# HGRN gate projection moved into the attention phase as filler work, with the HGRN norm gain folded into w_out and the first V weights loaded earlier

A Trainium2 kernel in Tile, reviewed for correctness before it was run.

## The reference

~~~python
import jax, jax.numpy as jnp
from jax import lax
import numpy as np
D_MODEL = 1024
BATCH = 1
SEQ = 2048
DEPTH = 1
CHUNK = 64
Q_BLOCK = 128
NORM_EPS = 1e-6
MASK_VALUE = -1e30
TINY = 1e-30
MIX_WIDTH = D_MODEL
HGRN_HEADS = 4
HGRN_WIDTH = MIX_WIDTH // 4
HGRN_KEY_DIM = HGRN_WIDTH // HGRN_HEADS
HGRN_VAL_DIM = HGRN_WIDTH // HGRN_HEADS
POOL_WINDOWS = (2, 4, 8, 16)
POOL_GROUPS = len(POOL_WINDOWS)
POOL_WIDTH = MIX_WIDTH // 4
POOL_GROUP_DIM = POOL_WIDTH // POOL_GROUPS
FOX_HEADS = 8
FOX_WIDTH = MIX_WIDTH // 2
FOX_HEAD_DIM = FOX_WIDTH // FOX_HEADS
IN_WIDTHS = (HGRN_WIDTH, HGRN_WIDTH, HGRN_WIDTH, HGRN_WIDTH,
             POOL_WIDTH, POOL_WIDTH,
             FOX_WIDTH, FOX_WIDTH, FOX_WIDTH, FOX_WIDTH, FOX_HEADS)
IN_WIDTH = int(sum(IN_WIDTHS))
IN_SPLIT_POINTS = tuple(int(v) for v in np.cumsum(IN_WIDTHS)[:-1])
kernel_name = "hybrid_hgrn2_pool_fox_stream_encoder"
def _rmsnorm(x, g):
    xf = x.astype(jnp.float32)
    y = xf * lax.rsqrt(jnp.mean(xf * xf, axis=-1, keepdims=True) + NORM_EPS)
    return (y * g.astype(jnp.float32)).astype(x.dtype)
def _hgrn2_chunkwise(q, k, v, log_f):
    B, T, H, dk = q.shape
    dv = v.shape[-1]
    n = T // CHUNK
    def to_chunks(a):
        return a.astype(jnp.float32).reshape(B, n, CHUNK, H, a.shape[-1]).transpose(1, 0, 3, 2, 4)
    qc, kc, vc, gc = to_chunks(q), to_chunks(k), to_chunks(v), to_chunks(log_f)
    pos = jnp.arange(CHUNK)
    causal = (pos[:, None] >= pos[None, :])[:, :, None]
    causal_f = causal.astype(jnp.float32)
    def step(S, inp):
        qi, ki, vi, gi = inp
        b = jnp.cumsum(gi, axis=2)
        diff = b[:, :, :, None, :] - b[:, :, None, :, :]
        decay = jnp.exp(jnp.where(causal, diff, 0.0)) * causal_f
        attn = jnp.einsum('bhtd,bhsd,bhtsd->bhts', qi, ki, decay)
        o = (jnp.einsum('bhts,bhsv->bhtv', attn, vi)
             + jnp.einsum('bhtd,bhdv->bhtv', qi * jnp.exp(b), S))
        b_last = b[:, :, -1, :]
        S = (jnp.exp(b_last)[..., None] * S
             + jnp.einsum('bhsd,bhsv->bhdv', ki * jnp.exp(b_last[:, :, None, :] - b), vi))
        return S, o
    S0 = jnp.zeros((B, H, dk, dv), jnp.float32)
    _, o = lax.scan(step, S0, (qc, kc, vc, gc))
    return o.transpose(1, 0, 3, 2, 4).reshape(B, T, H, dv)
def _multiscale_pool(u):
    B, T, _ = u.shape
    uf = u.astype(jnp.float32).reshape(B, T, POOL_GROUPS, POOL_GROUP_DIM)
    cs = jnp.pad(jnp.cumsum(uf, axis=1), ((0, 0), (1, 0), (0, 0), (0, 0)))
    t = jnp.arange(T, dtype=jnp.float32)
    outs = []
    for g, w in enumerate(POOL_WINDOWS):
        c = cs[:, :, g]
        upper = c[:, 1:]
        lower = jnp.pad(c[:, :T + 1 - w], ((0, 0), (w - 1, 0), (0, 0)))
        count = jnp.minimum(t + 1.0, float(w))[None, :, None]
        outs.append((upper - lower) / count - uf[:, :, g])
    return jnp.stack(outs, axis=2)
def _forgetting_attention(q, k, v, log_f):
    B, T, H, D = q.shape
    c = jnp.cumsum(log_f, axis=1).transpose(0, 2, 1)
    scale = D ** -0.5
    outs = []
    for i in range(T // Q_BLOCK):
        q0, q1 = i * Q_BLOCK, (i + 1) * Q_BLOCK
        s = jnp.einsum('bqhd,bkhd->bhqk', q[:, q0:q1], k[:, :q1]).astype(jnp.float32) * scale
        mask = (q0 + jnp.arange(Q_BLOCK))[:, None] >= jnp.arange(q1)[None, :]
        bias = jnp.where(mask, c[:, :, q0:q1, None] - c[:, :, None, :q1], 0.0)
        p = jax.nn.softmax(jnp.where(mask, s + bias, MASK_VALUE), axis=-1)
        outs.append(jnp.einsum('bhqk,bkhd->bqhd', p.astype(v.dtype), v[:, :q1]))
    return jnp.concatenate(outs, axis=1)
def setup_inputs(seed: int = 0) -> dict:
    key = jax.random.key(seed)
    ks = jax.random.split(key, 11)
    f32 = jnp.float32
    x = jax.random.normal(ks[0], (BATCH, SEQ, D_MODEL), f32)
    lower_bounds = jax.random.normal(ks[1], (DEPTH, HGRN_WIDTH), f32)
    pre_norm_g = 1.0 + 0.05 * jax.random.normal(ks[2], (DEPTH, D_MODEL), f32)
    w_in = jax.random.normal(ks[3], (DEPTH, D_MODEL, IN_WIDTH), f32) * D_MODEL ** -0.5
    hgrn_norm_g = 1.0 + 0.05 * jax.random.normal(ks[4], (DEPTH, HGRN_WIDTH), f32)
    fox_f_bias = jax.random.uniform(ks[5], (DEPTH, FOX_HEADS), f32, minval=1.0, maxval=4.0)
    pool_w = jax.random.normal(ks[6], (DEPTH, POOL_GROUPS, POOL_GROUP_DIM, POOL_GROUP_DIM), f32) * POOL_GROUP_DIM ** -0.5
    pool_scale = jax.random.uniform(ks[7], (DEPTH, POOL_WIDTH), f32, minval=0.5, maxval=1.5)
    w_out = jax.random.normal(ks[8], (DEPTH, MIX_WIDTH, D_MODEL), f32) * MIX_WIDTH ** -0.5
    post_norm_g = 1.0 + 0.05 * jax.random.normal(ks[9], (DEPTH, D_MODEL), f32)
    return {"x": x, "lower_bounds": lower_bounds, "pre_norm_g": pre_norm_g, "w_in": w_in,
            "hgrn_norm_g": hgrn_norm_g, "fox_f_bias": fox_f_bias, "pool_w": pool_w,
            "pool_scale": pool_scale, "w_out": w_out, "post_norm_g": post_norm_g}
def reference(x, lower_bounds, pre_norm_g, w_in, hgrn_norm_g, fox_f_bias, pool_w, pool_scale, w_out, post_norm_g):
    B, T, _ = x.shape
    p = jax.nn.softmax(lower_bounds.astype(jnp.float32), axis=0)
    lbs = jnp.cumsum(p, axis=0) - p[0]
    for l in range(DEPTH):
        h = _rmsnorm(x, pre_norm_g[l])
        proj = jnp.einsum('btd,de->bte', h, w_in[l])
        q_a, f_a, i_a, g_a, u_b, g_b, q_c, k_c, v_c, g_c, f_c = jnp.split(proj, IN_SPLIT_POINTS, axis=-1)
        lb = lbs[l]
        z = f_a.astype(jnp.float32)
        f_gate = lb + (1.0 - lb) * jax.nn.sigmoid(z)
        log_f_a = jnp.log(jnp.maximum(f_gate, TINY))
        k_a = (1.0 - lb) * jax.nn.sigmoid(-z)
        hshape = (B, T, HGRN_HEADS, HGRN_KEY_DIM)
        o_a = _hgrn2_chunkwise(jax.nn.silu(q_a).reshape(hshape), k_a.reshape(hshape),
                               i_a.reshape(B, T, HGRN_HEADS, HGRN_VAL_DIM), log_f_a.reshape(hshape))
        o_a = _rmsnorm(o_a, hgrn_norm_g[l].reshape(HGRN_HEADS, HGRN_VAL_DIM)).reshape(B, T, HGRN_WIDTH)
        o_a = o_a.astype(x.dtype) * jax.nn.silu(g_a)
        pooled = _multiscale_pool(u_b)
        o_b = jnp.einsum('btgc,gcd->btgd', pooled, pool_w[l].astype(jnp.float32)).reshape(B, T, POOL_WIDTH)
        o_b = (o_b * pool_scale[l].astype(jnp.float32)).astype(x.dtype) * jax.nn.silu(g_b)
        log_f_c = jax.nn.log_sigmoid((f_c + fox_f_bias[l]).astype(jnp.float32))
        fshape = (B, T, FOX_HEADS, FOX_HEAD_DIM)
        o_c = _forgetting_attention(q_c.reshape(fshape), k_c.reshape(fshape), v_c.reshape(fshape), log_f_c)
        o_c = o_c.reshape(B, T, FOX_WIDTH).astype(x.dtype) * jax.nn.silu(g_c)
        mixed = jnp.concatenate([o_a, o_b, o_c], axis=-1)
        y = jnp.einsum('bte,ed->btd', mixed, w_out[l])
        x = x + _rmsnorm(y, post_norm_g[l])
    return x
_drawn_inputs = setup_inputs
def setup_inputs(seed=0):
    import zlib
    import numpy as np
    out = dict(_drawn_inputs(seed))
    spreads = {}
    factors = {}
    for name, (base, spread) in spreads.items():
        noise = np.random.default_rng([zlib.crc32(name.encode()), seed]).standard_normal(out[name].shape)
        drawn = base * np.exp(spread * noise) if base else spread * noise
        out[name] = __import__('jax').numpy.asarray(drawn.astype(out[name].dtype))
    for name, factor in factors.items():
        out[name] = (out[name] * factor).astype(out[name].dtype)
    return out
~~~

## The kernel before

This version passed the check below.

Parts that the change does not touch are left out, as marked.

~~~python
import math
from contextlib import ExitStack
import concourse.bass as bass
import concourse.tile as tile
from concourse import mybir
from concourse.bass import ds, ts
from concourse.masks import make_identity
from concourse._compat import with_exitstack
F16 = mybir.dt.float16
BF16 = mybir.dt.bfloat16
F32 = mybir.dt.float32
I32 = mybir.dt.int32
I8 = mybir.dt.int8
AF = mybir.ActivationFunctionType
ALU = mybir.AluOpType
AX = mybir.AxisListType
PSUM = bass.MemoryType.PSUM
T = 2048
D = 1024
P = 128
NT = T // P
KC = D // P
GT = 512
NG = T // GT
EPS = 1e-6
TINY = 1e-30
SW = 256.0
SH = 16.0
INV = 1.0 / (SW * SH)
SM = 16.0
SV = 16.0
LEVELS = (64, 32, 16, 8, 4, 2)
WK = 2
NQ = 4
LEAD = 6
MTL = 3
BANKS = dict(mx=3, st=2, o=1, ty=2)
TAIL = (("ty", "ty"), ("st", "st"), ("mx", "mx"), ("mx", "o", "ty"))
GATE = 8
LAG = 4
GCPRE = 8
RATE = 0.45
POOL_LV = (64, 32, 16, 8, 4, 2)
LOGP = math.log(256.0)
NEG = -1e30
QA, FA, IA, GA, UB, GB, QC, KCOL, VC, GC, FC = (
    0, 256, 512, 768, 1024, 1280, 1536, 2048, 2560, 3072, 3584)
@with_exitstack
def kernel_body(
    ctx: ExitStack,
    tc: tile.TileContext,
    x, lower_bounds, pre_norm_g, w_in, hgrn_norm_g, fox_f_bias,
    pool_w, pool_scale, w_out, post_norm_g,
    out,
):
    nc = tc.nc
    V, S, G, PE = nc.vector, nc.scalar, nc.gpsimd, nc.tensor
# ... lines 58 to 61 left out
    cp = ctx.enter_context(tc.tile_pool(name="cp", bufs=1))
    spool = ctx.enter_context(tc.tile_pool(name="spool", bufs=3))
    S.preload_act_table_set("natural_log_exp_and_others")
    idf = cp.tile([P, P], F32, tag="idf", name="idf")
    make_identity(nc, idf)
    cneg = cp.tile([P, 8], F32, tag="cneg", name="cneg")
    G.memset(cneg, -0.5)
    g256 = cp.tile([P, KC], F32, tag="g256", name="g256")
    nc.scalar.dma_start(g256, pre_norm_g.rearrange("o (k p) -> p (o k)", p=P), allow_slow_non_contiguous=True)
    V.tensor_scalar(g256, g256, SW, None, op0=ALU.mult)
    fcs = cp.tile([P, NT, 8], F32, tag="fcs", name="fcs")
    chi = cp.tile([P, P], F16, tag="chi", name="chi")
    clo = cp.tile([P, P], F16, tag="clo", name="clo")
    biasg = cp.tile([P, NG, P], F32, tag="biasg", name="biasg")
    cref8 = cp.tile([P, NG, 8], F32, tag="cref8", name="cref8")
    qh_d = tc.dram_tile([4, P, T], F16, name="qh_d")
    ql_d = tc.dram_tile([4, P, T], F16, name="ql_d")
    kh_d = tc.dram_tile([4, P, T], F16, name="kh_d")
    kl_d = tc.dram_tile([4, P, T], F16, name="kl_d")
    na_d = tc.dram_tile([T, 256], F32, name="na_d")
    gc_d = tc.dram_tile([T, 512], F32, name="gc_d")
    c_d = tc.dram_tile([4, 8, T], F16, name="c_d")
    mh_d = tc.dram_tile([T, 6 * P], F16, name="mh_d")
    ml_d = tc.dram_tile([T, 6 * P], F16, name="ml_d")
    bh_d = tc.dram_tile([NT, P, 2, P], F16, name="bh_d")
    bl_d = tc.dram_tile([NT, P, 2, P], F16, name="bl_d")
    state = {"step": 0}
    phA = ExitStack()
    hpool = ctx.enter_context(tc.tile_pool(name="hpool", bufs=1, reuse_waits="tile"))
    wpool = phA.enter_context(tc.tile_pool(name="wpool", bufs=3, reuse_waits="tile"))
    phP = ExitStack()
    psA = phP.enter_context(tc.tile_pool(name="psA", bufs=1, space=PSUM, reuse_waits="tile"))
    def big(i, name):
        return hpool.tile([P, KC, T // 2], F16, tag=f"big{i}", name=name)
# ... lines 96 to 99 left out
    def pj(name):
        return psA.tile([P, 512], F32, tag="pj", name=name, bufs=2)
    def pm(name):
        return psA.tile([P, 512], F32, tag="pm", name=name, bufs=6)
    ordered = [True]
    def sp(ins):
        if ordered[0]:
            tc.keep_in_program_order(ins)
        return ins
    def w_parts(segs, name, pool=None, hi_eng=None, stage=None, extra=0):
        n = sum(w for _, w in segs)
        pool = pool or wpool
        wh = pool.tile([P, KC, n + extra], F16, tag="wh", name=f"wh_{name}")
        wl = pool.tile([P, KC, n + extra], F16, tag="wl", name=f"wl_{name}")
        staged = {}
        def load(q):
            if stage:
                st = stage(f"wst_{name}_{q}").rearrange("p (k n) -> p k n", k=WK)
            else:
                st = wpool.tile([P, WK, n], F32, tag="wst", name=f"wst_{name}_{q}", bufs=3)
            o = 0
            for c0, w in segs:
                sp(nc.sync.dma_start(st[:, :, o:o + w],
                                     win[q * WK * P:(q + 1) * WK * P, c0:c0 + w].rearrange("(k p) c -> p k c", p=P)))
                o += w
# ... lines 125 to 135 left out
        return (wh, wl), load, halves
    def load_w(segs, name, pool=None):
        w, load, halves = w_parts(segs, name, pool)
        for q in range(KC // WK):
            load(q)
            halves(q)
        return w
    def proj_cm(ps, w, c0, g):
        wh, wl = w
        hh, hl = h_at(g * GT, GT)
        i = 0
        for a, b in ((wh, hh), (wl, hh), (wh, hl)):
            for k in range(KC):
                PE.matmul(ps, a[:, k, c0:c0 + P], b[:, k, :], start=i == 0, stop=i == 3 * KC - 1)
                i += 1
    def proj_tm(ps, w, c0, n, t):
        wh, wl = w
        hh, hl = h_at(t * P, P)
# ... lines 154 to 160 left out
    def x_dma(xpool, t, tag="xt"):
        xt = (xpool if tag == "xt" else ap).tile([P, D], F32, tag=tag, name=f"xt{t}", bufs=2)
        sp(nc.sync.dma_start(xt, xf[t * P:(t + 1) * P, :]))
        xts[t] = xt
    def x_parts(xpool, t, tag="xt"):
# ... lines 166 to 168 left out
        ss = xpool.tile([P, 4], F32, tag="ss", name=f"ss{t}", bufs=2)
        xh = xpool.tile([P, D], F16, tag="xh", name=f"xh{t}", bufs=2)
        xl = xpool.tile([P, D], F16, tag="xl", name=f"xl{t}", bufs=2)
# ... lines 172 to 187 left out
    ap = xs.enter_context(tc.tile_pool(name="apool", bufs=2, side="right", reuse_waits="tile"))
# ... lines 189 to 194 left out
    def t512(tag, nm, bufs=2):
        return ap.tile([P, GT], F32, tag=tag, name=nm, bufs=bufs)
    def tmp(nm):
        return t512("tmp", nm, 4)
    def hgrn_f(g, ct, wf, bank=None):
# ... lines 200 to 237 left out
        el = ap.tile([P, 4], F32, tag="el", name=f"el{u}", bufs=2)
# ... lines 239 to 258 left out
    def hgrn_unit(g, ct, va):
# ... lines 260 to 262 left out
        at = ap.tile([P, 2, 4, P], F32, tag="at", name=f"at{u}", bufs=2)
# ... lines 264 to 277 left out
        for li, h in enumerate(LEVELS):
            X = t512("X", f"X{u}_{h}", 4)
            Z = Zs[zc[0] % NZ]
# ... lines 281 to 293 left out
            for hh in range(2):
                r = slice(64 * hh, 64 * hh + 64)
                V.tensor_tensor(Z[r, :, hh, :].rearrange("p t (n h) -> p t n h", h=h), X5[r, :, :, 1, :], qv[r, :, :, 1, :], op=ALU.mult)
            pl = pm(f"pl{u}_{h}")
            plv = pl.rearrange("p (t u c) -> p t u c", t=4, u=2)
            for tt in range(4):
                PE.matmul(plv[:, tt].rearrange("p u c -> p (u c)"), X[:, tt * P:(tt + 1) * P], Z[:, tt].rearrange("p u c -> p (u c)"),
                          start=tt == 0, stop=tt == 3, skip_group_check=True)
            nb = 64 // h
            for hh in range(2):
                dst = at[:, hh].rearrange("p t (n two h) -> p t n two h", two=2, h=h)[:, :, :, 1, :]
                V.copy_predicated(dst, masks[h].rearrange("p (n h) -> p n h", h=h).unsqueeze(1).to_broadcast([P, 4, nb, h]),
                                  plv[:, :, hh].rearrange("p t (n h) -> p t n h", h=h))
            if li == 1:
                pu = pm(f"pu{u}")
                for tt in range(4):
                    PE.matmul(pu[:, tt * P:(tt + 1) * P], khT[:, tt * P:(tt + 1) * P], va[:, tt, ct * P:(ct + 1) * P],
                              start=tt == 0, stop=tt == 3, skip_group_check=True)
                olds = []
                for tt in range(4):
                    old = Sst[ct][Scur[ct] % NS]
                    Scur[ct] += 1
                    new = Sst[ct][Scur[ct] % NS]
                    olds.append(old)
                    for hh in range(2):
                        r = slice(64 * hh, 64 * hh + 64)
                        V.scalar_tensor_tensor(new[r, r], old[r, r], f["el"][r, tt:tt + 1],
                                               pu[r, tt * P + 64 * hh:tt * P + 64 * hh + 64], op0=ALU.mult, op1=ALU.add)
            if li == 3:
                po = pm(f"po{u}")
                for tt in range(4):
                    PE.matmul(po[:, tt * P:(tt + 1) * P], f["qh"][:, tt * P:(tt + 1) * P], olds[tt], start=tt == 0, stop=False,
                              skip_group_check=True)
            if li % 2 == 1:
                yield "L"
        for tt in range(4):
            for hh in range(2):
                c = 64 * hh
                PE.matmul(po[:, tt * P + c:tt * P + c + 64], at[:, hh, tt, :], va[:, tt, ct * P + c:ct * P + c + 64],
                          start=False, stop=(tt == 3 and hh == 1), skip_group_check=True)
        sq = tmp(f"sq{u}")
        S.activation(sq, po, AF.Square, bias=0.0, scale=1.0)
        rs = ap.tile([P, 16], F32, tag="rs", name=f"rs{u}", bufs=2)
        V.tensor_reduce(rs[:, 0:8], sq.rearrange("p (u v) -> p u v", v=64), op=ALU.add, axis=AX.X)
        V.tensor_scalar(rs[:, 0:8], rs[:, 0:8], 1.0 / 64, EPS / (INV * INV), op0=ALU.mult, op1=ALU.add)
        G.tensor_tensor(rs[:, 8:16], rs[:, 0:8], cneg, op=ALU.pow)
        ma = t512("ma", f"ma{u}", 1)
        V.tensor_tensor(ma.rearrange("p (u v) -> p u v", v=64), po.rearrange("p (u v) -> p u v", v=64),
                        rs[:, 8:16].unsqueeze(2).to_broadcast([P, 8, 64]), op=ALU.mult)
        nc.sync.dma_start(na_d[g * GT:(g + 1) * GT, ct * P:(ct + 1) * P].rearrange("(t p) c -> p t c", p=P),
                          ma.rearrange("p (t c) -> p t c", t=4))
        yield "D"
    def split(pool, src, scale, nm, n=GT):
        hi = pool.tile([P, GT], F16, tag="sph", name=f"{nm}h")[:, :n]
        lo = pool.tile([P, GT], F16, tag="spl", name=f"{nm}l")[:, :n]
        S.activation(hi, src, AF.Copy, bias=0.0, scale=scale)
        if scale == 1.0:
            V.tensor_tensor(lo, src, hi, op=ALU.subtract)
        else:
            V.scalar_tensor_tensor(lo, src, scale, hi, op0=ALU.mult, op1=ALU.subtract)
        return hi, lo
    def store_cm(src, ct, g):
        for v, dst in zip(split(spool, src, 1.0, f"mb{ct}_{g}_"), (bh_d, bl_d)):
            nc.sync.dma_start(dst[4 * g:4 * g + 4, :, ct, :].rearrange("t p c -> p t c"),
                              v.rearrange("p (t c) -> p t c", t=4))
    def store_tm(src, slot, g):
        for v, dst in zip(split(spool, src, 1.0, f"mx{slot}_{g}_"), (mh_d, ml_d)):
            nc.sync.dma_start(dst[g * GT:(g + 1) * GT, slot * P:(slot + 1) * P].rearrange("(t p) c -> p t c", p=P),
                              v.rearrange("p (t c) -> p t c", t=4))
    def kq_chunk(nm, half, c, g, w, hd, ld):
        ps = pj(f"p{nm}{half}{c}{g}")
        proj_cm(ps, w, c * P, g)
        hi, lo = split(spool, ps, INV, f"{nm}{half}{c}{g}")
        ct = 2 * half + c
        nc.sync.dma_start(hd[ct, :, g * GT:(g + 1) * GT], hi)
        nc.sync.dma_start(ld[ct, :, g * GT:(g + 1) * GT], lo)
    def kq_blocks():
        todo = [("k", KCOL, 1, kh_d, kl_d), ("q", QC, 0, qh_d, ql_d), ("q", QC, 1, qh_d, ql_d)]
        ws = [load_w([(todo[0][1] + 256, 256)], "k1")]
        yield
        for n, (nm, base, half, hd, ld) in enumerate(todo):
            if n + 1 < len(todo):
                nx = todo[n + 1]
                ws.append(load_w([(nx[1] + 256 * nx[2], 256)], f"{nx[0]}{nx[2]}"))
            else:
                ws.append(load_w([(GA, 256)], "ga"))
            for c in range(2):
                for g in range(NG):
                    kq_chunk(nm, half, c, g, ws[n], hd, ld)
                    yield
        state["wga"] = ws[-1]
    xstk = ExitStack()
    gwp = xstk.enter_context(tc.tile_pool(name="gwp", bufs=1, side="right", reuse_waits="tile"))
    xpool = xstk.enter_context(tc.tile_pool(name="xpool", bufs=2, side="right", reuse_waits="tile"))
    units = [(g, ct) for g in range(NG) for ct in range(2)]
    def new_tokens(g):
        return ap.tile([P, 4, 256], F32, tag="va", name=f"va{g}", bufs=2)
    toks = {0: new_tokens(0)}
    x_dma(xpool, 0)
    wi, load, halves = w_parts([(IA, 256)], "i", hi_eng=G, stage=tmp, extra=8)
# ... lines 394 to 406 left out
    halves(1)
    sp(V.tensor_tensor(wfc, wfc, g256.unsqueeze(2).to_broadcast([P, KC, 8]), op=ALU.mult))
    sp(V.tensor_copy(wi[0][:, :, 256:264], wfc))
    sp(V.tensor_tensor(wi[1][:, :, 256:264], wfc, wi[0][:, :, 256:264], op=ALU.subtract))
    next(x1)
    halves(2)
# ... lines 413 to 437 left out
    lbt = ap.tile([P, 8], F32, tag="lbt", name="lbt", bufs=1)
    nc.sync.dma_start(lbt[:, 0:2], lower_bounds.rearrange("o (c p) -> p (o c)", p=P), allow_slow_non_contiguous=True)
    lb_e = ap.tile([P, 2], F32, tag="lb_e", name="lb_e", bufs=1)
    V.tensor_tensor(lb_e, lbt[:, 0:2], lbt[:, 0:2], op=ALU.subtract)
    S.activation(lb_e, lb_e, AF.Exp, bias=0.0, scale=1.0)
    lb_r = ap.tile([P, 2], F32, tag="lb_r", name="lb_r", bufs=1)
# ... lines 444 to 457 left out
    d0 = ap.tile([P, GT], F32, tag="d0", name="d0", bufs=1)
    G.memset(d0, 1.0)
    G.memset(d0.rearrange("p (n t) -> p n t", t=P)[:, :, 0:1], 0.0)
    odd = ap.tile([P, 2], F32, tag="odd", name="odd", bufs=1)
# ... lines 462 to 464 left out
    for h in LEVELS:
        m = ap.tile([P, 64], I8, tag=f"m{h}", name=f"m{h}", bufs=1)
# ... lines 467 to 473 left out
    mdiag = ap.tile([P, P], F32, tag="mdiag", name="mdiag", bufs=1)
# ... lines 475 to 479 left out
    idh = cp.tile([P, P], F16, tag="idh", name="idh")
    V.tensor_copy(idh, idf)
    idb = cp.tile([P, P], BF16, tag="idb", name="idb")
    V.tensor_copy(idb, idf)
    negq = cp.tile([P, P], BF16, tag="negq", name="negq")
# ... lines 485 to 487 left out
    negk = cp.tile([P, P], BF16, tag="negk", name="negk")
# ... lines 489 to 491 left out
    NS = 5
    Sst, Scur = [], [0, 0]
    for ct in range(2):
        Sst.append([])
        for i in range(NS):
            s0 = ap.tile([P, P], F32, tag=f"S{ct}_{i}", name=f"S{ct}_{i}", bufs=1)
            V.memset(s0, 0.0)
            Sst[ct].append(s0)
    NZ = 3
    Zs = []
    for i in range(NZ):
        z = ap.tile([P, 4, 2, 64], F32, tag=f"Z{i}", name=f"Z{i}", bufs=1)
# ... lines 504 to 589 left out
    vp = ctx.enter_context(tc.tile_pool(name="vp", bufs=1, side="right", reuse_waits="tile"))
    Vt = vp.tile([P, NT, 8, 130], F16, tag="Vt", name="Vt")
    G.memset(Vt[:, :, :, 64:65], SV)
    K2, KA = [None] * NG, [None] * NG
    for c in range(2):
        K2[c] = vp.tile([P, 8, GT], F16, tag=f"K2_{c}", name=f"K2_{c}")
        KA[c] = vp.tile([P, 8, GT], F16, tag=f"KA_{c}", name=f"KA_{c}")
    QMs, QQs, QBs = [], [], []
    for i in range(NQ):
        qm = vp.tile([P, GT], F16, tag=f"QM{i}", name=f"QM{i}")
        G.memset(qm[64:68], 256.0)
        G.memset(qm[64:66], 0.0)
        qb = vp.tile([P, GT], F16, tag=f"QB{i}", name=f"QB{i}")
# ... lines 603 to 605 left out
        QQs.append(vp.tile([P, GT], F16, tag=f"QQ{i}", name=f"QQ{i}"))
    bs = ExitStack()
    fp = bs.enter_context(tc.tile_pool(name="fpool", bufs=1, side="right", reuse_waits="tile"))
    def fgates():
        fb = fp.tile([P, 8], F32, tag="fb", name="fb")
        nc.sync.dma_start(fb, fox_f_bias[0:1, :].to_broadcast([P, 8]))
        iot = fp.tile([P, P], I32, tag="iot", name="iot")
        G.iota(iot, pattern=[[1, P]], base=P, channel_multiplier=-1)
        V.tensor_scalar(iot, iot, 7, None, op0=ALU.bitwise_and)
        dlt = fp.tile([P, P], F32, tag="dlt", name="dlt")
        V.tensor_scalar(dlt, iot, 0, None, op0=ALU.is_equal)
        A0 = fp.tile([P, P], F32, tag="A0", name="A0")
        G.affine_select(out=A0, in_=dlt, pattern=[[1, P]], compare_op=ALU.is_ge, fill=0.0, base=-8, channel_multiplier=-1)
        V.tensor_tensor(fcs, fcs, fb.unsqueeze(1).to_broadcast([P, NT, 8]), op=ALU.add)
        fz = fcs.rearrange("p n h -> p (n h)")
        ea = fp.tile([P, P], F32, tag="ea", name="ea")
        S.activation(ea, fz, AF.Abs, bias=0.0, scale=1.0)
        S.activation(ea, ea, AF.Exp, bias=0.0, scale=-1.0)
        S.activation(ea, ea, AF.Ln, bias=1.0, scale=1.0)
        V.scalar_tensor_tensor(ea, fz, 0.0, ea, op0=ALU.min, op1=ALU.subtract)
        c256 = fp.tile([P, P], F16, tag="c256", name="c256")
        G.memset(c256, 256.0)
        Bs, Ls = [], []
        for g in range(NG):
            Bg = fp.tile([P, P], F32, tag=f"B{g}", name=f"B{g}")
            G.affine_select(out=Bg, in_=dlt, pattern=[[0, P]], compare_op=ALU.is_ge, fill=0.0,
                            base=32 * g - 1, channel_multiplier=-1)
            Lg = fp.tile([P, P], F32, tag=f"L{g}", name=f"L{g}")
            V.tensor_tensor(Lg, A0, Bg, op=ALU.subtract)
            Bs.append(Bg)
            Ls.append(Lg)
        ones = fp.tile([P, P], F32, tag="ones", name="ones")
        G.memset(ones, 1.0)
# ... lines 639 to 641 left out
        lfT = fp.tile([P, P], F32, tag="lfT", name="lfT")
        V.tensor_copy(lfT, p1[:, :P])
        cw = fp.tile([P, P], F32, tag="cw", name="cw")
        V.tensor_tensor_scan(cw, ones, lfT, initial=0.0, op0=ALU.mult, op1=ALU.add)
        totb = fp.tile([P, P], F32, tag="totb", name="totb")
        V.tensor_scalar(totb, ones, cw[:, P - 1:P], None, op0=ALU.mult)
# ... lines 648 to 650 left out
        for g in range(NG):
            PE.matmul(pdl[:, g:g + 1], Ls[g], totb[:, 0:1], start=g == 0, stop=g == NG - 1, skip_group_check=True)
            PE.matmul(pcr[:, 8 * g:8 * g + 8], totb, Bs[g][:, 0:8], start=g == 0, stop=g == NG - 1, skip_group_check=True)
        dl = fp.tile([P, NG], F32, tag="dl", name="dl")
        V.tensor_copy(dl, pdl[:, :NG])
        V.tensor_scalar(cref8.rearrange("p g h -> p (g h)"), pcr[:, :32], 8.0, None, op0=ALU.mult)
        crs = []
        for g in range(NG):
            cr = fp.tile([P, P], F32, tag=f"crel{g}", name=f"crel{g}")
            V.tensor_scalar(cr, cw, dl[:, g:g + 1], None, op0=ALU.add)
            crs.append(cr)
        c32 = fp.tile([P, P], F32, tag="c32", name="c32")
        V.tensor_scalar(c32, crs[0], -1.0 / 32, None, op0=ALU.mult)
        V.tensor_copy(chi, c32)
        V.tensor_tensor(clo, c32, chi, op=ALU.subtract)
        for i, src in enumerate((c256, c256, chi, clo)):
            nc.sync.dma_start(c_d[i].rearrange("h (t c) -> t h c", c=P), src)
        yield
        pb = pm("pbias")
        for g in range(NG):
            PE.transpose(pb[:, g * P:(g + 1) * P], crs[g], idf)
        V.tensor_scalar(biasg.rearrange("p g c -> p (g c)"), pb, -1.0, LOGP, op0=ALU.mult, op1=ALU.add)
        yield
    fg = fgates()
# ... lines 675 to 682 left out
    bp = bs.enter_context(tc.tile_pool(name="bpool", bufs=2, side="right", reuse_waits="tile"))
    pscl = bp.tile([P, 2], F32, tag="pscl", name="pscl", bufs=1)
    nc.sync.dma_start(pscl, pool_scale.rearrange("o (c p) -> p (o c)", p=P), allow_slow_non_contiguous=True)
    V.tensor_scalar(pscl, pscl, SM * INV * 0.5, None, op0=ALU.mult)
    def kload(c):
        tok = ds(c * GT, GT)
# ... lines 689 to 692 left out
    def v_block(half):
        w = load_w([(VC + 256 * half, 256)], f"v{half}") if half else wv0
        for t in range(NT):
            ps = pj(f"pv{half}_{t}")
            proj_tm(ps[:, :256], w, 0, 256, t)
            pv = ps[:, :256].rearrange("p (h d) -> p h d", d=64)
            vh = Vt[:, t, 4 * half:4 * half + 4, 0:64]
            S.activation(vh, pv, AF.Copy, bias=0.0, scale=INV * SV)
            V.scalar_tensor_tensor(Vt[:, t, 4 * half:4 * half + 4, 65:129], pv, INV * SV, vh, op0=ALU.mult, op1=ALU.subtract)
            yield
    def pool_block(wu, wgb):
        later = None
        for ct in range(2):
            pw = bp.tile([P, P], F32, tag="pw", name=f"pw{ct}", bufs=2)
            V.memset(pw, 0.0)
            for q in range(2):
                nc.sync.dma_start(pw[64 * q:64 * q + 64, 64 * q:64 * q + 64], pool_w[0, 2 * ct + q])
            wins = (2, 4) if ct == 0 else (8, 16)
            cor = bp.tile([P, 16], F32, tag="cor", name=f"cor{ct}", bufs=2)
            G.iota(cor, pattern=[[1, 16]], base=1, channel_multiplier=0, allow_small_or_imprecise_dtypes=True)
            invw = bp.tile([P, 1], F32, tag="invw", name=f"invw{ct}", bufs=2)
            for q in range(2):
                r = slice(64 * q, 64 * q + 64)
                V.tensor_scalar(cor[r], cor[r], float(wins[q]), 1.0 / wins[q], op0=ALU.min, op1=ALU.mult)
                V.memset(invw[r], 1.0 / wins[q])
            V.reciprocal(cor, cor)
            carry = None
            for g in range(NG):
                pu = pj(f"pu{ct}{g}")
                proj_cm(pu, wu, ct * P, g)
                ut = bp.tile([P, 16 + GT], F32, tag="ut", name=f"ut{ct}{g}", bufs=2)
                if g == 0:
                    V.memset(ut[:, 0:16], 0.0)
                else:
                    V.tensor_copy(ut[:, 0:16], carry[:, GT:GT + 16])
                S.activation(ut[:, 16:], pu, AF.Copy, bias=0.0, scale=INV)
                carry = ut
                cur, n = ut, 16 + GT
                accs = {}
                wd = 1
                while wd < wins[1]:
                    nx = bp.tile([P, 16 + GT], F32, tag=f"acc{wd.bit_length() % 2}", name=f"acc{ct}{g}_{wd}", bufs=1)
                    s0 = 2 * wd - 1
                    G.tensor_tensor(nx[:, s0:], cur[:, s0:], cur[:, s0 - wd:n - wd], op=ALU.add)
                    wd *= 2
                    accs[wd] = nx
                    cur = nx
                po = bp.tile([P, GT], F32, tag="po", name=f"po{ct}{g}", bufs=2)
                for q in range(2):
                    r = slice(64 * q, 64 * q + 64)
                    src = accs[wins[q]]
                    if g == 0:
                        V.tensor_tensor(src[r, 16:32], src[r, 16:32], cor[r], op=ALU.mult)
                    V.scalar_tensor_tensor(po[r], src[r, 16:], invw[r], ut[r, 16:], op0=ALU.mult, op1=ALU.subtract)
                pg = pj(f"pgb{ct}{g}")
                proj_cm(pg, wgb, ct * P, g)
                gt = bp.tile([P, GT], F32, tag="gtb", name=f"gtb{ct}{g}", bufs=2)
                S.activation(gt, pg, AF.Tanh, bias=0.0, scale=INV * 0.5)
                V.scalar_tensor_tensor(gt, gt, 1.0, pg, op0=ALU.add, op1=ALU.mult)
                if later:
                    later()
                def later(ct=ct, g=g, po=po, gt=gt, pw=pw):
                    pp = pm(f"pp{ct}{g}")
                    PE.matmul(pp, pw, po, start=True, stop=True)
                    mb = bp.tile([P, GT], F32, tag="mb", name=f"mb{ct}{g}", bufs=1)
                    V.scalar_tensor_tensor(mb, pp, pscl[:, ct:ct + 1], gt, op0=ALU.mult, op1=ALU.mult)
                    store_cm(mb, ct, g)
                yield
        yield
        later()
    wv0 = load_w([(VC, 256)], "v0")
    gnb = bp.tile([P, 256], F32, tag="gnb", name="gnb", bufs=1)
    nc.sync.dma_start(gnb, hgrn_norm_g[0:1, :].to_broadcast([P, 256]))
    V.tensor_scalar(gnb, gnb, SM * INV * 0.5, None, op0=ALU.mult)
    for t in range(NT):
        rows = slice(t * P, (t + 1) * P)
        na = bp.tile([P, 256], F32, tag="na", name=f"na{t}", bufs=2)
        nc.sync.dma_start(na, na_d[rows, :])
        pg = pj(f"pga{t}")
        proj_tm(pg[:, :256], state["wga"], 0, 256, t)
        ga = bp.tile([P, 256], F32, tag="ga", name=f"ga{t}", bufs=1)
        S.activation(ga, pg[:, :256], AF.Tanh, bias=0.0, scale=INV * 0.5)
        V.scalar_tensor_tensor(ga, ga, 1.0, pg[:, :256], op0=ALU.add, op1=ALU.mult)
        G.tensor_tensor(na, na, gnb, op=ALU.mult)
        V.tensor_tensor(na, na, ga, op=ALU.mult)
        for v, dst in zip(split(spool, na, 1.0, f"mxa{t}_", 256), (mh_d, ml_d)):
            nc.sync.dma_start(dst[rows, 0:256], v[:, 0:256])
    for half in range(2):
        for _ in v_block(half):
            pass
    kload(0)
    kload(1)
    wu = load_w([(UB, 256)], "u")
    wgb = load_w([(GB, 256)], "gb")
    for _ in pool_block(wu, wgb):
        pass
    wgc = [load_w([(GC + 256 * half, 256)], f"gc{half}") for half in range(2)]
    bs.close()
    phP.close()
    wk = ctx.enter_context(tc.tile_pool(name="wk", bufs=2, side="right", reuse_waits="tile"))
    psB = ctx.enter_context(tc.tile_pool(name="psB", bufs=1, space=PSUM, reuse_waits="tile"))
    def bank(tag, name):
        return psB.tile([P, 512], F32, tag=tag, name=name, bufs=BANKS[tag])
    def gc_steps():
        for t in range(NT):
            for half in range(2):
                ps = bank("ty", f"pgc{half}_{t}")
                proj_tm(ps[:, :256], wgc[half], 0, 256, t)
                gt = wk.tile([P, 256], F32, tag="gtc", name=f"gtc{half}_{t}", bufs=2)
                S.activation(gt, ps[:, :256], AF.Tanh, bias=0.0, scale=INV * 0.5)
                V.scalar_tensor_tensor(gt, gt, 1.0, ps[:, :256], op0=ALU.add, op1=ALU.mult)
                nc.sync.dma_start(gc_d[t * P:(t + 1) * P, 256 * half:256 * half + 256], gt)
                yield
    lz = {}
    def wo_steps():
        woh, wol = big(0, "woh"), big(1, "wol")
        lz["woh"], lz["wol"] = woh, wol
        for k in range(KC):
            kr = (0, 1, 4, 5, 6, 7, 2, 3)[k]
            for q in range(2):
                cs = slice(512 * q, 512 * q + 512)
                st = wpool.tile([P, 512], F32, tag="wst", name=f"wo{k}_{q}", bufs=3)
                nc.sync.dma_start(st, wout[kr * P:(kr + 1) * P, cs])
                S.activation(woh[:, k, cs], st, AF.Copy, bias=0.0, scale=SW)
                V.scalar_tensor_tensor(wol[:, k, cs], st, SW, woh[:, k, cs], op0=ALU.mult, op1=ALU.subtract)
                yield
    def open_late():
        phA.close()
        kp = ctx.enter_context(tc.tile_pool(name="kp", bufs=1, reuse_waits="tile"))
        lz["kp"] = kp
        lz["gpo"] = kp.tile([P, D], F32, tag="gpo", name="gpo")
        for c in range(2, NG):
            kb = big(c, f"K_{c}")
            K2[c] = kb[:, 0:4, :].rearrange("p k (two t) -> p (k two) t", two=2)
            KA[c] = kb[:, 4:8, :].rearrange("p k (two t) -> p (k two) t", two=2)
            kload(c)
            if c == 2:
                out_loads(0)
                nc.sync.dma_start(lz["gpo"], post_norm_g[0:1, :].to_broadcast([P, D]))
                for _ in range(GATE):
                    yield
    order = [(g, h) for g in range(NG) for h in range(8)]
    def max_steps():
        for n, (g, h) in enumerate(order):
            i = n % NQ
            r = slice(64 * (h % 2), 64 * (h % 2) + 64)
            tok = ds(g * GT, GT)
            nc.sync.dma_start(QMs[i][0:64], qh_d[h // 2, r, tok])
# ... lines 841 to 843 left out
            M = wk.tile([P, 4, 4], F32, tag="M", name=f"M{g}_{h}", bufs=2) if g else None
            Mf = wk.tile([P, 4], F32, tag="Mf", name=f"Mf{g}_{h}", bufs=2)
            left = MTL if n else 0
            for qi in range(4):
                for c in range(g + 1):
                    last = c == g
                    w = (qi + 1) * P if last else GT
                    mx = bank("mx", f"mx{g}_{h}_{qi}_{c}")
                    PE.matmul(mx[:, :w], QMs[i][:68, qi * P:(qi + 1) * P], KA[c][:68, h, :w], start=True, stop=not last)
                    if last:
                        PE.matmul(mx[:, w - P:w], idb, negq, start=False, stop=True)
                    dst = M[:, qi, c:c + 1] if g else Mf[:, qi:qi + 1]
                    V.tensor_reduce(dst, mx[:, :w], op=ALU.max, axis=AX.X)
                    left -= 1
                    if left == 0:
                        mt()
                    yield n
            if g > 0:
                V.tensor_reduce(Mf, M[:, :, :g + 1], op=ALU.max, axis=AX.X)
            V.tensor_scalar(Mf, Mf, cref8[:, g, h:h + 1], -1.0 / 256, op0=ALU.add, op1=ALU.mult)
            Mc = wk.tile([P, 4, 2], F16, tag="Mc", name=f"Mc{g}_{h}", bufs=2)
            V.tensor_copy(Mc[:, :, 0], Mf)
# ... lines 866 to 876 left out
    def scores(n, g, h, j):
# ... lines 878 to 887 left out
        pf = wk.tile([P, GT], F32, tag="pf", name=f"pf{g}_{h}_{j}", bufs=3)
        ph = wk.tile([P, GT], F16, tag="ph", name=f"ph{g}_{h}_{j}", bufs=6)
        pl = wk.tile([P, GT], F16, tag="pl", name=f"pl{g}_{h}_{j}", bufs=5)
# ... lines 891 to 900 left out
    def values(n, g, h, j, ph, pl, q0):
# ... lines 902 to 912 left out
        if h % 2 == 0:
            state["oc"] = wk.tile([P, 4, P], F32, tag="oc", name=f"oc{g}_{h}", bufs=2)
            state["gt"] = wk.tile([P, 4, P], F32, tag="gt", name=f"gtl{g}_{h}", bufs=1)
            nc.sync.dma_start(state["gt"], gc_d[g * GT:(g + 1) * GT, (h // 2) * P:(h // 2 + 1) * P].rearrange("(q p) c -> p q c", p=P))
        oc, gt = state["oc"], state["gt"]
        rl = wk.tile([P, 4], F32, tag="rl", name=f"rl{g}_{h}", bufs=2)
# ... lines 919 to 926 left out
    def out_loads(t):
        kp = lz["kp"]
        mh = kp.tile([P, KC, P], F16, tag="mh", name=f"mh{t}", bufs=2)
        ml = kp.tile([P, KC, P], F16, tag="ml", name=f"ml{t}", bufs=2)
# ... lines 931 to 933 left out
        xr = kp.tile([P, D], F32, tag="xr", name=f"xr{t}", bufs=2)
        nc.sync.dma_start(xr, xf[t * P:(t + 1) * P, :])
        lz[t] = mh, ml, xr
    def out_tile(t, tags):
        kp, woh, wol, gpo = lz["kp"], lz["woh"], lz["wol"], lz["gpo"]
        mh, ml, xr = lz.pop(t)
        ss = kp.tile([P, 6], F32, tag="oss", name=f"oss{t}", bufs=2)
        yt = kp.tile([P, D], F32, tag="yt", name=f"yt{t}", bufs=2)
        cuts = (0, 512, 896, 1024) if t == NT - 1 else (0, 512, 1024)
        for q in range(len(cuts) - 1):
            w = cuts[q + 1] - cuts[q]
            py = bank(tags[q], f"y{t}_{q}")[:, :w]
            i = 0
            cs = slice(cuts[q], cuts[q + 1])
            for k in range(KC):
                for a, b in ((mh, woh), (mh, wol), (ml, woh)):
                    PE.matmul(py, a[:, k, :], b[:, k, cs], start=i == 0, stop=i == 3 * KC - 1)
                    i += 1
                if k < KC - 1:
# ... lines 953 to 955 left out
            junk = kp.tile([P, GT], BF16, tag="junk", name=f"ojunk{t}_{q}", bufs=1)
            S.activation(junk[:, :w], py, AF.Square, bias=0.0, scale=1.0, accum_out=ss[:, q:q + 1])
            V.tensor_tensor(yt[:, cs], py, gpo[:, cs], op=ALU.mult)
            yield
        for q in range(1, len(cuts) - 1):
            V.tensor_tensor(ss[:, q:q + 1], ss[:, q - 1:q], ss[:, q:q + 1], op=ALU.add)
        V.tensor_scalar(ss[:, 4:5], ss[:, q:q + 1], 1.0 / D, EPS * (SM * SW) ** 2, op0=ALU.mult, op1=ALU.add)
        G.tensor_tensor(ss[:, 5:6], ss[:, 4:5], cneg[:, 0:1], op=ALU.pow)
        n = 2 if t == NT - 1 else 1
        for c in range(n):
            cs = slice(c * D // n, (c + 1) * D // n)
            V.scalar_tensor_tensor(yt[:, cs], yt[:, cs], ss[:, 5:6], xr[:, cs], op0=ALU.mult, op1=ALU.add)
            nc.sync.dma_start(outf[t * P:(t + 1) * P, cs], yt[:, cs])
    def out_steps():
        for t in range(NT):
            tail = t >= NT - 4
            tags = TAIL[t % 4] if tail else ("ty", "ty")
            while t // 4 >= state["done"]:
                yield False
            if t and t % 4 == 0:
                out_loads(t)
                for _ in range(4):
                    yield False
            for _ in out_tile(t, tags):
                yield True
    state["done"] = 0
    maxs = max_steps()
    outs = out_steps()
    gcs = gc_steps()
    pend = []
    durs = [4 * g + 4 for g, h in order]
    starts = [sum(durs[:n]) for n in range(len(order))]
    deadlines = []
    for n in range(len(order)):
        d0_ = durs[max(n - 1, 0)]
        y = durs[n] + 1 + (MTL + 1 if n == len(order) - 1 else 0)
        for k in range(y):
            deadlines.append(starts[n] - d0_ - LEAD + (k + 1) * d0_ / y)
    credit = 0.0
    def pop_value():
        a = pend.pop(0)
        values(*a)
        n, g, h, j = a[:4]
        if h == 7 and j == 4 * g + 3:
            state["closing"] = (state["step"] + 10, g)
    def fillers():
        wos = None
        for i, _ in enumerate(gcs):
            yield 1.5
            if i >= NT:
                wos = wos or wo_steps()
                next(wos, None)
        for _ in wos:
            yield 0.0
        for _ in open_late():
            yield None
        for got in outs:
            yield 0.64 if got else None
    fill = fillers()
    for _ in range(GCPRE):
        next(fill)
    step = 0
    for n, (g, h) in enumerate(order):
        for j in range(4 * g + 4):
            while deadlines and deadlines[0] <= step:
                deadlines.pop(0)
                next(maxs, None)
            pend.append((n, g, h, j) + scores(n, g, h, j))
            if "closing" in state and state["step"] >= state["closing"][0]:
                state["done"] = state.pop("closing")[1] + 1
            credit += RATE
            while credit > 0.0:
                cost = next(fill, None)
                if cost is None:
                    credit = 0.0
                else:
                    credit -= cost
            if len(pend) > LAG:
                pop_value()
            step += 1
    while pend:
        pop_value()
    state["done"] = NG
    for _ in outs:
        pass
_INS = ['x', 'lower_bounds', 'pre_norm_g', 'w_in', 'hgrn_norm_g', 'fox_f_bias', 'pool_w', 'pool_scale', 'w_out', 'post_norm_g']
_OUTS = [((1, 2048, 1024), 'float32')]
def kernel(**inputs):
# ... lines 1044 to 1050 left out
    for name in _INS:
        a = _np.ascontiguousarray(inputs[name])
        arrays[f"in_{name}_dram"] = a
        args.append(nc.dram_tensor(f"in_{name}_dram", a.shape, _mybir.dt.from_np(a.dtype), kind="ExternalInput").ap())
    for i, (shape, dtype) in enumerate(_OUTS):
        dt = _mybir.dt.from_np(_np.dtype(dtype))
        args.append(nc.dram_tensor(f"out_{i}_dram", shape, dt, kind="ExternalOutput").ap())
# ... lines 1058 to 1063 left out
~~~

## The change

The HGRN output gate leaves its serial loop ahead of the V projection and becomes a generator, `ga_steps`, whose steps fill TensorE gaps during attention ahead of the existing `gc_steps`. The HGRN norm gain is folded into the first 256 rows of `w_out`, and the constant `SM * INV * 0.5` goes into the HGRN rms factor, so the gate needs one multiply fewer. The `v0` weights take the prefetch place that `ga` held. `chi` and `clo` move to a short-lived pool to make room for the new `na` tile.

~~~diff
--- before.py
+++ after.py
@@ -28,8 +28,9 @@
 SH = 16.0
 INV = 1.0 / (SW * SH)
 SM = 16.0
 SV = 16.0
+SA = 1.0 / (SM * INV * 0.5)
 LEVELS = (64, 32, 16, 8, 4, 2)
 WK = 2
 NQ = 4
 LEAD = 6
@@ -39,8 +40,9 @@
 GATE = 8
 LAG = 4
 GCPRE = 8
 RATE = 0.45
+GATE_COST = 0.85
 POOL_LV = (64, 32, 16, 8, 4, 2)
 LOGP = math.log(256.0)
 NEG = -1e30
 QA, FA, IA, GA, UB, GB, QC, KCOL, VC, GC, FC = (
@@ -68,11 +70,10 @@
     G.memset(cneg, -0.5)
     g256 = cp.tile([P, KC], F32, tag="g256", name="g256")
     nc.scalar.dma_start(g256, pre_norm_g.rearrange("o (k p) -> p (o k)", p=P), allow_slow_non_contiguous=True)
     V.tensor_scalar(g256, g256, SW, None, op0=ALU.mult)
+    ghn = cp.tile([P, 2], F32, tag="ghn", name="ghn")
     fcs = cp.tile([P, NT, 8], F32, tag="fcs", name="fcs")
-    chi = cp.tile([P, P], F16, tag="chi", name="chi")
-    clo = cp.tile([P, P], F16, tag="clo", name="clo")
     biasg = cp.tile([P, NG, P], F32, tag="biasg", name="biasg")
     cref8 = cp.tile([P, NG, 8], F32, tag="cref8", name="cref8")
     qh_d = tc.dram_tile([4, P, T], F16, name="qh_d")
     ql_d = tc.dram_tile([4, P, T], F16, name="ql_d")
@@ -334,9 +335,9 @@
         sq = tmp(f"sq{u}")
         S.activation(sq, po, AF.Square, bias=0.0, scale=1.0)
         rs = ap.tile([P, 16], F32, tag="rs", name=f"rs{u}", bufs=2)
         V.tensor_reduce(rs[:, 0:8], sq.rearrange("p (u v) -> p u v", v=64), op=ALU.add, axis=AX.X)
-        V.tensor_scalar(rs[:, 0:8], rs[:, 0:8], 1.0 / 64, EPS / (INV * INV), op0=ALU.mult, op1=ALU.add)
+        V.tensor_scalar(rs[:, 0:8], rs[:, 0:8], SA * SA / 64, EPS * SA * SA / (INV * INV), op0=ALU.mult, op1=ALU.add)
         G.tensor_tensor(rs[:, 8:16], rs[:, 0:8], cneg, op=ALU.pow)
         ma = t512("ma", f"ma{u}", 1)
         V.tensor_tensor(ma.rearrange("p (u v) -> p u v", v=64), po.rearrange("p (u v) -> p u v", v=64),
                         rs[:, 8:16].unsqueeze(2).to_broadcast([P, 8, 64]), op=ALU.mult)
@@ -375,14 +376,14 @@
             if n + 1 < len(todo):
                 nx = todo[n + 1]
                 ws.append(load_w([(nx[1] + 256 * nx[2], 256)], f"{nx[0]}{nx[2]}"))
             else:
-                ws.append(load_w([(GA, 256)], "ga"))
+                ws.append(load_w([(VC, 256)], "v0"))
             for c in range(2):
                 for g in range(NG):
                     kq_chunk(nm, half, c, g, ws[n], hd, ld)
                     yield
-        state["wga"] = ws[-1]
+        state["wv0"] = ws[-1]
     xstk = ExitStack()
     gwp = xstk.enter_context(tc.tile_pool(name="gwp", bufs=1, side="right", reuse_waits="tile"))
     xpool = xstk.enter_context(tc.tile_pool(name="xpool", bufs=2, side="right", reuse_waits="tile"))
     units = [(g, ct) for g in range(NG) for ct in range(2)]
@@ -660,8 +661,10 @@
             V.tensor_scalar(cr, cw, dl[:, g:g + 1], None, op0=ALU.add)
             crs.append(cr)
         c32 = fp.tile([P, P], F32, tag="c32", name="c32")
         V.tensor_scalar(c32, crs[0], -1.0 / 32, None, op0=ALU.mult)
+        chi = fp.tile([P, P], F16, tag="chi", name="chi")
+        clo = fp.tile([P, P], F16, tag="clo", name="clo")
         V.tensor_copy(chi, c32)
         V.tensor_tensor(clo, c32, chi, op=ALU.subtract)
         for i, src in enumerate((c256, c256, chi, clo)):
             nc.sync.dma_start(c_d[i].rearrange("h (t c) -> t h c", c=P), src)
@@ -759,25 +762,11 @@
                     store_cm(mb, ct, g)
                 yield
         yield
         later()
-    wv0 = load_w([(VC, 256)], "v0")
-    gnb = bp.tile([P, 256], F32, tag="gnb", name="gnb", bufs=1)
-    nc.sync.dma_start(gnb, hgrn_norm_g[0:1, :].to_broadcast([P, 256]))
-    V.tensor_scalar(gnb, gnb, SM * INV * 0.5, None, op0=ALU.mult)
-    for t in range(NT):
-        rows = slice(t * P, (t + 1) * P)
-        na = bp.tile([P, 256], F32, tag="na", name=f"na{t}", bufs=2)
-        nc.sync.dma_start(na, na_d[rows, :])
-        pg = pj(f"pga{t}")
-        proj_tm(pg[:, :256], state["wga"], 0, 256, t)
-        ga = bp.tile([P, 256], F32, tag="ga", name=f"ga{t}", bufs=1)
-        S.activation(ga, pg[:, :256], AF.Tanh, bias=0.0, scale=INV * 0.5)
-        V.scalar_tensor_tensor(ga, ga, 1.0, pg[:, :256], op0=ALU.add, op1=ALU.mult)
-        G.tensor_tensor(na, na, gnb, op=ALU.mult)
-        V.tensor_tensor(na, na, ga, op=ALU.mult)
-        for v, dst in zip(split(spool, na, 1.0, f"mxa{t}_", 256), (mh_d, ml_d)):
-            nc.sync.dma_start(dst[rows, 0:256], v[:, 0:256])
+    wv0 = state["wv0"]
+    nc.sync.dma_start(ghn, hgrn_norm_g.rearrange("o (c p) -> p (o c)", p=P), allow_slow_non_contiguous=True)
+    V.tensor_scalar(ghn, ghn, SW, None, op0=ALU.mult)
     for half in range(2):
         for _ in v_block(half):
             pass
     kload(0)
@@ -785,15 +774,30 @@
     wu = load_w([(UB, 256)], "u")
     wgb = load_w([(GB, 256)], "gb")
     for _ in pool_block(wu, wgb):
         pass
+    wga = load_w([(GA, 256)], "ga")
     wgc = [load_w([(GC + 256 * half, 256)], f"gc{half}") for half in range(2)]
     bs.close()
     phP.close()
     wk = ctx.enter_context(tc.tile_pool(name="wk", bufs=2, side="right", reuse_waits="tile"))
     psB = ctx.enter_context(tc.tile_pool(name="psB", bufs=1, space=PSUM, reuse_waits="tile"))
     def bank(tag, name):
         return psB.tile([P, 512], F32, tag=tag, name=name, bufs=BANKS[tag])
+    def ga_steps():
+        for t in range(NT):
+            rows = slice(t * P, (t + 1) * P)
+            na = wk.tile([P, 256], F32, tag="na", name=f"na{t}", bufs=1)
+            nc.sync.dma_start(na, na_d[rows, :])
+            ps = bank("ty", f"pga{t}")
+            proj_tm(ps[:, :256], wga, 0, 256, t)
+            ga = wk.tile([P, 256], F32, tag="gtc", name=f"ga{t}", bufs=2)
+            S.activation(ga, ps[:, :256], AF.Tanh, bias=0.0, scale=INV * 0.5)
+            V.scalar_tensor_tensor(ga, ga, 1.0, ps[:, :256], op0=ALU.add, op1=ALU.mult)
+            G.tensor_tensor(na, na, ga, op=ALU.mult)
+            for v, dst in zip(split(spool, na, 1.0, f"mxa{t}_", 256), (mh_d, ml_d)):
+                nc.sync.dma_start(dst[rows, 0:256], v[:, 0:256])
+            yield
     def gc_steps():
         for t in range(NT):
             for half in range(2):
                 ps = bank("ty", f"pgc{half}_{t}")
@@ -812,10 +816,11 @@
             for q in range(2):
                 cs = slice(512 * q, 512 * q + 512)
                 st = wpool.tile([P, 512], F32, tag="wst", name=f"wo{k}_{q}", bufs=3)
                 nc.sync.dma_start(st, wout[kr * P:(kr + 1) * P, cs])
-                S.activation(woh[:, k, cs], st, AF.Copy, bias=0.0, scale=SW)
-                V.scalar_tensor_tensor(wol[:, k, cs], st, SW, woh[:, k, cs], op0=ALU.mult, op1=ALU.subtract)
+                sc = ghn[:, kr:kr + 1] if kr < 2 else SW
+                S.activation(woh[:, k, cs], st, AF.Copy, bias=0.0, scale=sc)
+                V.scalar_tensor_tensor(wol[:, k, cs], st, sc, woh[:, k, cs], op0=ALU.mult, op1=ALU.subtract)
                 yield
     def open_late():
         phA.close()
         kp = ctx.enter_context(tc.tile_pool(name="kp", bufs=1, reuse_waits="tile"))
@@ -981,8 +986,9 @@
     state["done"] = 0
     maxs = max_steps()
     outs = out_steps()
     gcs = gc_steps()
+    gas = ga_steps()
     pend = []
     durs = [4 * g + 4 for g, h in order]
     starts = [sum(durs[:n]) for n in range(len(order))]
     deadlines = []
@@ -999,10 +1005,12 @@
         if h == 7 and j == 4 * g + 3:
             state["closing"] = (state["step"] + 10, g)
     def fillers():
         wos = None
+        for _ in gas:
+            yield GATE_COST
         for i, _ in enumerate(gcs):
-            yield 1.5
+            yield GATE_COST
             if i >= NT:
                 wos = wos or wo_steps()
                 next(wos, None)
         for _ in wos:
~~~

## The check

The check is the build for the chip, then a run in the instruction-level simulator with its race detector on. The run must end, and the outputs must be finite and agree with the reference within bounds. The ways it can end:

A. it passes
B. a data race: two accesses to the same memory (SBUF, PSUM or DRAM) that nothing orders, a PSUM bank conflict among them
C. a semaphore race: a wait that different increments can meet, or an increment or clear that is not ordered with a wait and can change what the wait sees
D. deadlock or hang: instructions wait on each other for ever, whether the build finds the cycle, the simulator stops, or the run times out
E. NaN or inf turns up in an output or on the way
F. wrong values: finite, but they differ from the reference by more than the check allows
G. a read of memory that was never written or still holds another tile's data, or an access out of bounds
H. the build refuses the kernel: no space, an operand or instruction that the hardware rules do not allow, or a check of the builder such as low-precision accumulation
I. the chip stops the program with an error

## The review, before the run

**Least trusted place: the order of `gc_d` writes and reads under the new `fillers`.** For g=0 that covers rows 0 to 511, so `gc_steps` for t=0..3 must already be traced. Tile orders accesses by the order in which the code issues them. A read issued before its write only makes the write wait for the read.

Before the change, `for _ in range(GCPRE): next(fill)` with `GCPRE = 8` ran gc t=0..3 for both halves, which is exactly what g=0 needs. Now `fillers` starts with `for _ in gas: yield GATE_COST`. The same eight calls therefore run ga t=0..7 and no gc step at all.

The main loop, counted through:
- `LAG = 4`, so the value pass for (g=0, h=0, j=3) pops at step 7. The left-out lines of `values` presumably return early for earlier j; without that return the read would come sooner still.
- By step 7 the credit is 8 × 0.45 = 3.6. At 0.85 a step that allows 5 fillers, 13 in all with the eight before the loop. The ga stage alone has 16, so `gc_d` has not been written when h=0 reads it.
- h=2 at step 15: 7.2 credit gives 9, 17 in all, so one gc step (t=0, half 0). Rows 128 to 511 are unwritten.
- h=4 at step 23: 13 + 8 = 21, five gc steps. Half 1 of t=2 and t=3 is missing.
- h=6 at step 31: 17 + 8 = 25, nine gc steps, so it is covered.
- g=1, h=0 at step 43: 24 + 8 = 32, sixteen gc steps, t=0..7, so it is covered.

So the first three head pairs of g=0 take a gate from DRAM that nothing has written. The builder may refuse the read, or the simulator may deliver NaN into the gate product. No semaphore repairs this, because the trace itself has the order wrong.

**Other places checked**
- `mh_d` columns 0:256: all 16 ga steps precede `open_late`, which issues `out_loads(0)`. Safe.
- `na_d`: written by the HGRN units long before `ga_steps`. Safe.
- `wh`/`wl`, three buffers: `wga`, `wgc[0]` and `wgc[1]` are live together and fill all three. They replace `v1`, `u` and `gb`, whose readers are finished by then. No slot cycle.
- `woh`/`wol` over `big0`/`big1`: `wo_steps` still starts at gc index 16, after the ga steps and gc t=0..7. Safe.
- K chunks 2 and 3: `open_late` begins near step 75, ahead of the g=2 maxima near step 82. Safe.
- PSUM: `pga` uses the existing `ty` tag with two buffers. The total stays at 8 banks.
- `na` with one buffer, and `gtc` shared by both gates: only serialisation.
- SBUF: the Trainium skill's SBUF page leaves about 208 KiB per partition. From the visible tiles, the left pools take about 107.5 KB, `vp` 78.3 KB and `wk` about 26.9 KB with `na`. Less than 100 B remain, and moving `chi`/`clo` is what makes it fit. Tight, but it fits.
- `chi`/`clo` in `fp`: the `c_d` DMAs are traced before `bs.close()`. Safe.
- Numerics: `SA` = 512, so `rs` carries 1/512 = `SM * INV * 0.5`. `EPS * SA * SA / (INV * INV)` scales to match.
- `ghn[:, kr:kr + 1]` for `kr < 2` matches `w_out` rows 0 to 255 and the first two slots of `mh`. Both the high and low halves use the same `sc`.
- `AF.Copy` with a per-partition scale: the Trainium skill's ScalarE page allows a `[128,1]` pointer scale. A small build risk remains.
- `state["wv0"]` is set where `wga` was, and `v_block` reads it only after it is bound.

Chances: A 5%, B 2%, C 1%, D 4%, E 29%, F 3%, G 51%, H 4%, I 1%.

Forecast: G

## The result

The version produced NaN or inf.

~~~text
NonfiniteError: gc_d_83 has 65536 nan elements, 100%
~~~

## The repair

A later version passed the same check. Against the failing version:

~~~diff
--- before.py
+++ after.py
@@ -1000,22 +1000,23 @@
     credit = 0.0
     def pop_value():
         a = pend.pop(0)
         values(*a)
         n, g, h, j = a[:4]
         if h == 7 and j == 4 * g + 3:
             state["closing"] = (state["step"] + 10, g)
     def fillers():
         wos = None
-        for _ in gas:
-            yield GATE_COST
         for i, _ in enumerate(gcs):
             yield GATE_COST
+            if i == NT - 1:
+                for _ in gas:
+                    yield GATE_COST
             if i >= NT:
                 wos = wos or wo_steps()
                 next(wos, None)
         for _ in wos:
             yield 0.0
         for _ in open_late():
             yield None
         for got in outs:
             yield 0.64 if got else None
~~~

## Why

**The fault.** The lines are in `fillers` and just after it:

- `for _ in gas:` / `yield GATE_COST` now stands ahead of `for i, _ in enumerate(gcs):`.
- `for _ in range(GCPRE):` / `next(fill)` with `GCPRE = 8` is unchanged.

In the code shown, `gc_d` has one writer, `gc_steps`, and one reader, the load of `state["gt"]` in `values`. For g=0 each load covers rows 0 to 511, which are t=0..3.

In the version that passed, the eight calls before the loop ran gc steps for t=0..3, both halves, so every g=0 load followed its writes. After the change the same eight calls run ga t=0..7 and no gc step.

Tile derives dependencies from the order in which the code issues accesses. A load issued before its store does not wait for that store, and the store waits for the load. Tile adds no semaphore that would repair this.

**The count.** A value pass pops four steps after its scores, so the load for head pair h of g=0 is issued at step 4h + 7 at the latest. Each step adds 0.45 of credit and each gate step costs 0.85.

| Pair | Step | Filler calls so far | gc steps among them | Loaded block already written |
|---|---|---|---|---|
| h=0 | 7 | 8 + 5 = 13 | 0 | nothing |
| h=2 | 15 | 8 + 9 = 17 | 1 (t=0, half 0) | 128 of 512 rows |
| h=4 | 23 | 8 + 13 = 21 | 5 | half 1 of t=0 and t=1: 256 of 512 rows |
| h=6 | 31 | 8 + 17 = 25 | 9 | all |

**The message.** `gc_d_83 has 65536 nan elements, 100%` fits the first row. One load is 512 rows by 128 columns, which is 65536 elements. A gc store is 128 by 256, or 32768, and the whole of `gc_d` is 1048576. At the steps in the table, only the load for h=0 finds its block wholly unwritten. `gc_d` was never written by then, and the simulator fills such memory with NaN. The outcome is a nonfinite value and not a refused read.

**The repair.** Two parts of it matter:

- Removing the leading `for _ in gas:` loop makes the eight early calls gc t=0..3 again. This removes the fault, because each g=0 store is issued before its load and Tile orders the pair. It is a cure and does not merely silence the check.
- Running `gas` at `if i == NT - 1:` decides where the ga steps go instead. By then gc t=0..7 is issued, which covers g=0 and g=1. The load for g=1, h=0 comes at step 43 if it is issued at j=7, by which time 8 + 24 = 32 calls have run: 16 gc and 16 ga. All ga steps still precede `wo_steps`, which begins at `i >= NT`, and `open_late` with its `out_loads(0)`.

The later version passed with the diff as shown, so the folding of `ghn` into `w_out`, `SA`, the move of `chi` and `clo`, the earlier `v0` load, the `na` tile and `GATE_COST = 0.85` did not have to change for it to pass. By the same count, `GCPRE = 24` alone would also put the g=0 stores first (not run).

**Not settled.** The message names no trip. The left-out lines of `values` fix the exact step at which the load is issued. If it came earlier than j=3, no more would have been written, and the load for h=2 would also find its block wholly unwritten.

## On a chip

Yes, by the code: the g=0 loads for head pairs 0, 2 and 4 would take whatever bytes DRAM held, so those heads would be gated with wrong data in those of rows 0 to 511 that were not yet written, and nothing shown would stop the program. The Trainium skill's DMA page says that only a wait on the first DMA's completion semaphore orders a dependent DMA, and here the store is issued after the load. What the unwritten DRAM would contain is shown nowhere (not run).

## The review in hindsight

The review found the cause and then chose another letter, G at 51% against E at 29%. The deciding step was "The same eight calls therefore run ga t=0..7 and no gc step at all", followed by the credit count showing zero gc steps by step 7. The 100% and the 65536 elements in the message agree with that count.

The letter was left open in "The builder may refuse the read, or the simulator may deliver NaN into the gate product". That could have been closed from the code. `gc_d = tc.dram_tile([T, 512], F32, name="gc_d")` is one tile made once, with no tag shared with another tile in the code shown, and `gc_steps` is the only writer shown. There was only memory never written, in an F32 DRAM tile. Such F32 DRAM memory reads as NaN in the simulator, so the nonfinite check was the likelier first report.

## What to carry to other kernels

When a new producer is put at the front of a generator that is drained by a fixed count of calls or by credit, recount which steps that count now covers. Then check each reader's trips against it, not just the first. Tile orders accesses as the code issues them, so a DRAM scratch load issued before its store gets no wait on that store. If that DRAM scratch tile is float and was never written, expect the simulator to report NaN, and compare the reported element count with the shape of each load.
